# A change to a kernel

A Trainium2 kernel in raw Bass. Each change is traced through the code before it is run; then its result is given, and at the end why.

## The inputs

From the reference program:

~~~python
D_MODEL = 1024
BATCH = 1
SEQ = 1024
DEPTH = 2
H_MLA = 8
MLA_NOPE = 64
MLA_ROPE = 32
MLA_V = 64
Q_LORA = 384
KV_LORA = 256
H_DSA = 4
DSA_DIM = 64
H_IDX = 8
D_IDX = 32
TOPK_MAX = 256
H_DIFF = 4
DIFF_QK = 32
DIFF_V = 2 * DIFF_QK
D_MIX = H_MLA * MLA_V + H_DSA * DSA_DIM + H_DIFF * DIFF_V
D_FF = 4 * D_MODEL
N_BUCKETS = 32
MAX_DISTANCE = 128
N_BIAS_HEADS = H_DSA + H_DIFF
ROPE_BASE = 10000.0
Q_BLOCK = 128
EPS = 1e-6
NEG = -1e30
IN_SPLITS = (
    Q_LORA, KV_LORA, MLA_ROPE,
    H_DSA * DSA_DIM, DSA_DIM, DSA_DIM,
    H_IDX * D_IDX, D_IDX, H_IDX,
    H_DIFF * 2 * DIFF_QK, H_DIFF * 2 * DIFF_QK, H_DIFF * DIFF_V,
)
IN_OFFSETS = tuple(int(o) for o in np.cumsum(IN_SPLITS)[:-1])
N_IN = int(sum(IN_SPLITS))
kernel_name = "hymba_mla_dsa_diff_trunk"
_drawn_inputs = setup_inputs
def setup_inputs(seed: int = 0) -> dict:
    key = jax.random.key(seed)
    ks = jax.random.split(key, 16)
    f32 = jnp.float32
    def nrm(k, shape, fan_in):
        return jax.random.normal(k, shape, f32) * (fan_in ** -0.5)
    def gain(k, shape):
        return 1.0 + 0.05 * jax.random.normal(k, shape, f32)
    return {
        "x": jax.random.normal(ks[0], (BATCH, SEQ, D_MODEL), f32),
        "positions": jnp.broadcast_to(jnp.arange(SEQ, dtype=jnp.int32), (BATCH, SEQ)),
        "rel_bias": 0.5 * jax.random.normal(ks[1], (N_BUCKETS, N_BIAS_HEADS), f32),
        "norm_attn": gain(ks[2], (DEPTH, D_MODEL)),
        "w_in": nrm(ks[3], (DEPTH, D_MODEL, N_IN), D_MODEL),
        "q_norm": gain(ks[4], (DEPTH, Q_LORA)),
        "w_uq": nrm(ks[5], (DEPTH, Q_LORA, H_MLA * (MLA_NOPE + MLA_ROPE)), Q_LORA),
        "kv_norm": gain(ks[6], (DEPTH, KV_LORA)),
        "w_ukv": nrm(ks[7], (DEPTH, KV_LORA, H_MLA * (MLA_NOPE + MLA_V)), KV_LORA),
        "diff_lambda": 0.1 * jax.random.normal(ks[8], (DEPTH, 4, DIFF_QK), f32),
        "diff_subln": gain(ks[9], (DEPTH, DIFF_V)),
        "w_out": nrm(ks[10], (DEPTH, D_MIX, D_MODEL), D_MIX),
        "norm_mlp": gain(ks[11], (DEPTH, D_MODEL)),
        "w_up": nrm(ks[12], (DEPTH, D_MODEL, D_FF), D_MODEL),
        "w_down": nrm(ks[13], (DEPTH, D_FF, D_MODEL), D_FF),
        "norm_final": gain(ks[14], (D_MODEL,)),
    }
def setup_inputs(seed=0):
    import zlib
    import numpy as np
    out = dict(_drawn_inputs(seed))
    spreads = {}
    factors = {'q_norm': 8.0, 'kv_norm': 5.039}
    for name, (base, spread) in spreads.items():
        noise = np.random.default_rng([zlib.crc32(name.encode()), seed]).standard_normal(out[name].shape)
        drawn = base * np.exp(spread * noise) if base else spread * noise
        out[name] = __import__('jax').numpy.asarray(drawn.astype(out[name].dtype))
    for name, factor in factors.items():
        out[name] = (out[name] * factor).astype(out[name].dtype)
    return out
~~~

## The kernel

This version passes the check below. Parts that the changes do not touch are left out, as marked.

~~~python
import math
from contextlib import ExitStack
import numpy as np
import concourse.bass as bass
from concourse import mybir
ALU = mybir.AluOpType
ACT = mybir.ActivationFunctionType
AX = mybir.AxisListType
F32 = mybir.dt.float32
F32R = mybir.dt.float32r
BF16 = mybir.dt.bfloat16
I32 = mybir.dt.int32
U32 = mybir.dt.uint32
P = 128
D = 1024
S = 1024
L = 2
NT = S // P
KD = D // P
HALF = 512
Q_LORA, KV_LORA = 384, 256
KQ, KKV = Q_LORA // P, KV_LORA // P
# ... lines 23 to 31 left out
EPS = 1e-6
# ... lines 33 to 43 left out
C_CQ, C_CKV, C_KR, C_QB, C_KB, C_VB, C_QI, C_KI, C_WI, C_QC, C_KC, C_VC = (
    0, 384, 640, 672, 928, 992, 1056, 1312, 1344, 1352, 1608, 1864)
TILES = ([[(C_KB, 64), (C_WI, 32), (C_KI, 32)], [(C_QI, P)], [(C_QI + P, P)]]
         + [[(C_CQ + P * k, P)] for k in range(3)] + [[(C_CKV + P * k, P)] for k in range(2)]
# ... lines 48 to 57 stand in the diff
SC_W = sum((j + 1) * P for j in SC_T)
NIX = len(SC_T) * H_IDX
DVE_T = 4
BITS = 31
_behind = [0] + [KD * 2.5 * (e + 1) for e in range(NT)]
_behind += [_behind[-1] + KD * 4 * (e + 1) for e in range(2 * (NM - EARLY))]
# ... lines 64 to 96 left out
class Meeting:
    PRE, PER_LAYER = 1, 7
    def __init__(self, eng, sem, stood):
        self.eng, self.sem, self.stood, self.n = eng, sem, stood, 0
    def __call__(self, l=None, wait=True):
        self.n += 1
        self.eng.drain().then_inc(self.sem, 1)
        if not wait:
            return
        if l is None:
            self.eng.wait_ge(self.sem, 5 * self.n)
        else:
            self.eng.wait_ge(self.sem, l * (5 * self.PER_LAYER) + 5 * self.n)
        self.stand()
    def stand(self):
        self.eng.sem_inc(self.stood, 1)
    def layers_done(self):
        assert self.n == self.PRE + self.PER_LAYER, self.n
        self.n = self.PRE + self.PER_LAYER * L
UNITS = [(i, a) for i in range(NT) for a in range(2)]
NU = len(UNITS)
GROUPS = []
LAST_GROUP = []
for _u, (_i, _a) in enumerate(UNITS):
# ... lines 121 to 125 left out
def build(nc, A, out):
    ctx = ExitStack()
    with ctx:
        def sb(name, shape, dt=F32, on=ctx):
            return on.enter_context(nc.sbuf_tensor(name, shape, dt))
# ... lines 131 to 136 stand in the diff
        ident16 = sb("ident16", [P, P], BF16)
        ones = sb("ones", [P, P])
        causal16 = sb("causal16", [P, P], BF16)
        drop16 = sb("drop16", [P, P], BF16)
        caus16 = causal16[:]
        with ExitStack() as early:
            posi = sb("posi", [P, S], I32, early)
            posf = sb("posf", [P, S], F32, early)
            thr = sb("thr", [P, S // 4], F32, early)
# ... lines 146 to 149 left out
            Mr = sb("Mr", [P, STEP_SLOTS, S], F32R, early)
            bout = sb("bout", [P, 2, S], F32, early)
            bmask16 = sb("bmask16", [P, 240], BF16, early)
            ang = sb("ang", [P, S], F32, early)
            turn = sb("turn", [P, S], F32, early)
        gains = sb("gains", [P, 2 * KD + KQ + KKV + 1])
# ... lines 156 to 158 left out
        crms, minus_half = sb("crms", [P, 2, NT]), sb("minus_half", [P, 2, NT])
# ... lines 160 to 162 left out
        with ExitStack() as mlp:
            uh = sb("uh", [P, KG, S], F32R, mlp)
            ul = sb("ul", [P, KG, S], F32R, mlp)
            wdh = sb("wdh", [P, 2, KG, HALF], F32R, mlp)
            wdl = sb("wdl", [P, 2, KG, HALF], F32R, mlp)
            with ExitStack() as norm2:
                hb = sb("hb", [P, 2, S], F32, norm2)
                unused = sb("unused", [P, 2, S], F32, norm2)
            wuh = sb("wuh", [P, 2, KD, P], F32R, mlp)
            wul = sb("wul", [P, 2, KD, P], F32R, mlp)
            with ExitStack() as norm2:
                h2 = sb("h2", [P, 2, KD, P], F32, norm2)
            tq = sb("tq", [P, 4, HALF], F32, mlp)
# ... lines 176 to 182 stand in the diff
        Pr = sb("Pr", [P, 4, S])
        PT = sb("PT", [P, 2, S])
        vp = sb("vp", [P, NT, P])
        qpad = sb("qpad", [P, 4, P])
        wuq = sb("wuq", [P, KQ, 2 * QKD])
        wukv = qpad[:].rearrange("p (t k) n -> p t k n", t=2)
        o = 0
        def part(n, w=S):
# ... lines 191 to 194 left out
        cqT, ckvT, qbT = part(KQ), part(KKV), part(2)
# ... lines 196 to 199 left out
        qcT, kcT = part(2), part(2)
        vc = part(NT, 256)
        krT = part(1)
# ... lines 203 to 212 stand in the diff
        ss, rs = st[:, 0:8], st[:, 8:16]
        nmx, rsum, rrec = (rows_[:, k, :] for k in range(3))
        lsum, lexp, nlam, gsub2, eps = st[:, 32:34], st[:, 34:36], st[:, 36:37], st[:, 37:38], st[:, 38:39]
        cnt = st[:, 40:46]
        need = st[:, 46:52]
        drms = st[:, 56:88]
        key, cand, kmask, bit, inc, ge = (keys[:, j, :] for j in range(6))
# ... lines 220 to 228 stand in the diff
        def split_of(piece, up, down):
            if piece[0] == "up":
                return up[:, piece[1] % 2]
# ... lines 232 to 234 left out
        ps = ctx.enter_context(nc.psum_tensor("ps", [P, 8, HALF], F32))
        def pair(k):
            return ps[:, 2 * k:2 * k + 2, :].rearrange("p b n -> p (b n)")
        met, stood = sem("met"), sem("stood")
        consts_in, pos_in, table_in, x_in = sem("consts_in"), sem("pos_in"), sem("table_in"), sem("x_in")
        table_clear = sem("table_clear")
        bias_setup, angle_ready, rope_made = sem("bias_setup"), sem("angle_ready"), sem("rope_made")
        steps_ready, steps_used = sem("steps_ready"), sem("steps_used")
        bias_ready, bias_copied = sem("bias_ready"), sem("bias_copied")
        bias_stored = [sem("bias_stored0"), sem("bias_stored1")]
        gains_in = sem("gains_in")
# ... lines 246 to 252 stand in the diff
        cand_ready, sign_done = sem("cand_ready"), sem("sign_done")
        kr_turned, kr_copied, kr_roped = sem("kr_turned"), sem("kr_copied"), sem("kr_roped")
        diag_ready, rms_spread, rms_copied = sem("diag_ready"), sem("rms_spread"), sem("rms_copied")
        lam_sum, lam_exp = sem("lam_sum"), sem("lam_exp")
        wq_in, hp_ready, hp_copied, roped = sem("wq_in"), sem("hp_ready"), sem("hp_copied"), sem("roped")
        at = {}
        for kind in ("m", "s", "d"):
            at[kind] = {n: sem(f"{kind}_{n}") for n in ("q_ready", "v_ready", "s_ready", "max_ready", "s_free", "exp_done",
                                                        "p_ready", "turned", "pt_ready", "o_ready", "o_copied")}
        bias_in = {k: [sem(f"{k}_bias_in{j}") for j in range(4)] for k in ("s", "d")}
        dsq_ready, dsum_ready, dstd_ready = sem("dsq_ready"), sem("dsum_ready"), sem("dstd_ready")
        drms_ready, drms_turned, dmix_ready = sem("drms_ready"), sem("drms_turned"), sem("dmix_ready")
        wo_in, out_ready, out_added = sem("wo_in"), sem("out_ready"), sem("out_added")
        h2_scaled, h2_lead = sem("h2_scaled"), sem("h2_lead")
        raw_in = [sem("raw_in0"), sem("raw_in1")]
        lead_ready, raw_used = sem("lead_ready"), sem("raw_used")
        up_ready, up_relu, up_squared, up_lead, up_done = (sem("up_ready"), sem("up_relu"), sem("up_squared"),
                                                           sem("up_lead"), sem("up_done"))
        down_ready, down_added = sem("down_ready"), sem("down_added")
        gfin_in, y_ready, y_stored = sem("gfin_in"), sem("y_ready"), [sem("y_stored0"), sem("y_stored1")]
# ... lines 273 to 284 left out
        def win_count(m):
            return (sum(len(TILES[j]) for j in range(m % 2, m + 1, 2)),
                    sum(len(TILES[j]) for j in range(m % 2, NM, 2)))
        def acc_index(m, h):
            return 2 * m + h if m < EARLY else 2 * m + h + 1 + NT
# ... lines 290 to 294 left out
        def _(sp):
            meet = Meeting(sp, met, stood)
            for b in range(2):
                sp.sem_inc(bias_stored[b], AHEAD)
            sp.dma_start(cc[:], A["consts"]).then_inc(consts_in, 16)
            sp.dma_start(posi[:], A["positions"].partition_broadcast(P).rearrange("a b n -> a (b n)"))\
              .then_inc(pos_in, 16)
            sp.wait_ge(table_clear, 1)
            for q in range(4):
                sp.dma_start(tb[32 * q:32 * q + 32, 0, :], A["rel_bias"]).then_inc(table_in, 16)
                sp.dma_start(tb[32 * q + 1:32 * q + 32, 1, :], A["rel_bias"][0:31, :]).then_inc(table_in, 16)
            for t in range(NT):
                sp.dma_start(xs[:, t, :], x_v[:, t, :]).then_inc(x_in, 16)
            sp.wait_ge(x_in, 16 * NT)
            for i in range(NT):
                with sp.Fori(0, 4) as v:
                    for b in range(2):
                        sp.wait_ge(bias_copied, AHEAD + v * 2 + (8 * i + b + 1))
                        sp.dma_start(bias_d[bass.ds(v * 256 + (8 * i + b) * 128, P), 0:(i + 1) * P],
                                     bout[:, b, 0:(i + 1) * P]).then_inc(bias_stored[b], 16)
            for b in range(2):
                sp.wait_ge(bias_stored[b], AHEAD + 16 * 32)
            meet()
            with sp.Fori(0, L) as l:
                sp.dma_start(gains[:], A["gains"][bass.ds(l, 1)].rearrange("a p k -> (a p) k")).then_inc(gains_in, 16)
                sp.dma_start(lamb[:].rearrange("p a b -> p (a b)"),
                             A["diff_lambda"].rearrange("l a b -> l (a b)")[bass.ds(l, 1)]
                             .partition_broadcast(P).rearrange("p a n -> p (a n)")).then_inc(gains_in, 16)
                def load_tile(m):
                    at_ = 0
                    for c, w in TILES[m]:
                        sp.dma_start(Pr[:, m % 2, :].rearrange("p (k n) -> p k n", k=KD)[:, :, at_:at_ + w],
                                     layer(win_v, l, slice(None), slice(c, c + w))).then_inc(win_in[m % 2], 16)
                        at_ += w
                load_tile(0)
                load_tile(1)
# ... lines 331 to 339 stand in the diff
                    sp.wait_ge(hp_ready, AHEAD + l * 32 + hp * 8)
                    sp.dma_start(wuq[:], layer(wuq_v, l, slice(None), bass.ds(hp * (2 * QKD), 2 * QKD)))\
                      .then_inc(wq_in, 16)
                    for k in range(KKV):
                        cols = wukv_v[bass.ds(l, 1), :, k, bass.ds(hp * (2 * P), 2 * P)]
                        cols = cols.rearrange("a p (h t d) -> (a p) t h d", h=2, t=2)
                        for t in range(2):
# ... lines 347 to 353 stand in the diff
                for kind, maps, first_head in (("s", 1, 0), ("d", 2, 4)):
                    sm = at[kind]
                    with sp.Fori(0, 2) as hp:
                        for u, (i, a) in enumerate(UNITS):
                            old = max(u - 3, 0) * maps
                            sp.wait_ge(sm["s_free"], AHEAD + l * (2 * NU * maps) + hp * (NU * maps) + old)
                            n = (i + 1) * P
                            src = bias_v[i * P:(i + 1) * P, bass.ds(hp * 2 + (first_head + a), 1), 0:n]
                            sp.dma_start(bring[:, u % 4, 0:n], src.rearrange("q h k -> (q h) k"))\
                              .then_inc(bias_in[kind][u % 4], 16)
                    h = "sd".index(kind)
                    sp.dma_start(wo[:, h], layer(wout_v, l, slice(None), slice(HALF * h, HALF * h + HALF)))\
                      .then_inc(wo_in, 16)
                    meet(l)
                meet(l, wait=False)
                with sp.Fori(0, NG) as g:
                    for j, piece in enumerate(PIECES):
                        sp.wait_ge(raw_used, l * (NPC * NG) + g * NPC + (j + 1))
                        if piece[0] == "up":
                            to = raw[:, j % 2, :].rearrange("p (k n) -> p k n", k=KD)
                            v = layer(wup_v, l, slice(None), bass.ds(g * GF + piece[1] * P, P))
                        else:
                            _, h, r = piece
                            to = raw[:, j % 2, :].rearrange("p (k n) -> p k n", k=2)
                            v = layer(wdn_v, l, bass.ds(g * KG + 2 * r, 2), slice(HALF * h, HALF * h + HALF))
                        sp.dma_start(to, v).then_inc(raw_in[j % 2], 16)
                meet(l)
            meet.layers_done()
            sp.dma_start(vp[:].rearrange("p t n -> p (t n)"), A["norm_final"].partition_broadcast(P)).then_inc(gfin_in, 16)
            for t in range(NT):
                sp.wait_ge(y_ready, t + 1)
                sp.dma_start(out_v[:, t, :], Pr[:, t % 2, :]).then_inc(y_stored[t % 2], 16)
            for j in range(2):
                sp.wait_ge(y_stored[j], 16 * (NT // 2))
        @block.gpsimd
        def _(pool):
            meet = Meeting(pool, met, stood)
# ... lines 391 to 425 stand in the diff
                    for j, piece in enumerate(PIECES):
                        pool.wait_ge(lead_ready, l * (NPC * NG) + g * NPC + (j + 1))
                        pool.tensor_tensor(split_of(piece, wul, wdl), raw_of(j), split_of(piece, wuh, wdh).bitcast(F32),
                                           ALU.subtract).then_inc(raw_used, 1)
                meet(l)
        @block.tensor
        def _(pe):
            meet = Meeting(pe, met, stood)
# ... lines 434 to 438 left out
            for i in range(NT):
                n = (i + 1) * P
                halves = [(c, min(HALF, n - c)) for c in range(0, n, HALF)]
# ... lines 442 to 466 left out
            def attention(kind, maps, l, hp, pairs, scores):
# ... lines 468 to 470 left out
                def turn_(u):
                    i, a = UNITS[u]
                    pe.wait_ge(sm["p_ready"], base + u + 1)
                    for g in range(LAST_GROUP[u - 1] if u else 0, LAST_GROUP[u]):
                        _, b0, nb = GROUPS[g]
# ... lines 476 to 478 left out
                        for b in range(nb):
                            mm = pe.transpose(ps[:, 4 + g % 2, P * b:P * b + P],
                                              pslot(slot, S)[:, P * (b0 + b):P * (b0 + b) + P], const("ident"))
                        mm.then_inc(sm["turned"], 1)
                def pv(u):
# ... lines 484 to 487 left out
                    for b in range(i + 1):
                        w = vb[:, b, :] if kind == "s" else vp[:, b, 64 * a:64 * a + 64]
                        mm = pe.matmul(ps[0:64, 6 + u % 2, 0:P], w, PT[:, u % 2, P * b:P * b + P],
# ... lines 491 to 498 left out
                    if 0 <= s - 3 < NU:
                        pv(s - 3)
            with pe.Fori(0, L) as l:
# ... lines 502 to 521 stand in the diff
                mm.then_inc(proj_ready, 1)
                for j in range(NIX):
                    i = SC_T[j // H_IDX]
                    n = (i + 1) * P
                    pe.wait_ge(iq_ready, l * NIX + j + 1)
                    if j >= 2:
                        pe.wait_ge(is_relu, l * NIX + j - 1)
                    for c in range(0, n, HALF):
                        w = min(HALF, n - c)
# ... lines 531 to 547 stand in the diff
                            mm = pe.transpose(pair(1)[:, P * t:P * t + P], vbk[:, t, :], const("ident"))
                        mm.then_inc(kr_turned, 1)
                    if m == LATENTS_DONE:
                        pe.wait_ge(sq_ready, l * 2 * (KQ + KKV) + 2 * (KQ + KKV))
                        for n_, (k0, kn) in enumerate(((0, KQ), (KQ, KKV))):
                            for t in range(NT):
                                for k in range(kn):
                                    mm = pe.matmul(ps[:, 0, NT * n_ + t:NT * n_ + t + 1],
                                                   sq_slot(k0 + k)[:, P * t:P * t + P], ones[:, 0:1],
# ... lines 557 to 563 stand in the diff
                        mm.then_inc(rms_spread, 1)
                meet(l)
                with pe.Fori(0, 4) as hp:
                    sm = at["m"]
# ... lines 568 to 570 left out
                    def bank():
                        if g >= 4:
                            pe.wait_ge(hp_copied, l * 32 + hp * 8 + (g - 3))
                        return ps[:, 4 + g % 4, :]
                    for a in range(2):
                        for h in range(2):
                            to = bank()
                            for k in range(KQ):
                                mm = pe.matmul(to[0:QKD, :], wuq[:, k, QKD * a:QKD * a + QKD],
                                               cqT[:, k, HALF * h:HALF * h + HALF], start=(k == 0), stop=(k == KQ - 1))
                            mm.then_inc(hp_ready, 1)
                            g += 1
                    for h in range(2):
                        to = bank()
# ... lines 585 to 589 left out
                    for h in range(2):
                        to = bank()
# ... lines 592 to 599 left out
                    def scores(u, c, base):
# ... lines 601 to 604 left out
                        for c0 in range(0, n, HALF):
                            w = min(HALF, n - c0)
                            last = c0 + w == n
# ... lines 608 to 685 left out
                with pe.Fori(0, NG) as g:
                    pieces = l * (NPC * NG) + g * NPC
                    def three(to, wh, wl, ah, al, first, last):
                        pe.matmul(to, wh, ah, start=first, stop=False)
                        pe.matmul(to, wh, al, start=False, stop=False)
                        return pe.matmul(to, wl, ah, start=False, stop=last)
# ... lines 692 to 728 left out
        def _(act_):
            meet = Meeting(act_, met, stood)
            act_.sem_inc(bias_copied, AHEAD)
            for i in range(NT):
                n = (i + 1) * P
                with act_.Fori(0, 4) as v:
                    for b in range(2):
                        act_.wait_ge(bias_ready, v * 2 + (8 * i + b + 1))
                        act_.wait_ge(bias_stored[b], AHEAD + v * 16 + 64 * i)
                        act_.activation(bout[:, b, 0:n], pair(b)[:, 0:n], ACT.Copy).then_inc(bias_copied, 1)
            act_.wait_ge(angle_ready, 1)
            act_.activation(ropeT[:], turn[:], ACT.Sin).then_inc(rope_made, 1)
            meet()
            def rms(nidx, t, unused_):
                act_.activation(unused_, xs[:, t, :], ACT.Square, accum_out=ss[:, t:t + 1])
                act_.drain()
                act_.activation(ss[:, t:t + 1], ss[:, t:t + 1], ACT.Sqrt, bias=eps, scale=1.0 / D).then_inc(std_ready, 1)
                act_.drain()
            def attention(kind, maps, l, hp, pairs, queries):
# ... lines 748 to 768 left out
                def evac(u):
                    for g in range(LAST_GROUP[u - 1] if u else 0, LAST_GROUP[u]):
                        _, b0, nb = GROUPS[g]
# ... lines 772 to 774 left out
                        act_.activation(PT[:, u % 2, P * b0:P * (b0 + nb)], ps[:, 4 + g % 2, 0:P * nb], ACT.Copy)\
# ... lines 776 to 782 left out
                        evac(s - 2)
                    if s < NU:
                        exps(s)
# ... lines 786 to 793 stand in the diff
                def copy_tile(m, h):
                    a = acc_index(m, h)
                    act_.wait_ge(proj_ready, l * NACC + a + 1)
                    b = ps[:, 4 + a % 4, :]
                    hs = slice(HALF * h, HALF * h + HALF)
                    if 1 <= m <= 2:
                        r = copy(qiT[:, m - 1, hs], b)
                    elif m == 0:
                        copy(krT[:, 0, hs], b)
                        copy(kbR[0:64, 0, hs], b[0:64, :])
                        copy(kbR[64:128, 0, hs], b[0:64, :])
                        for q in range(4):
                            r = copy(kiR[32 * q:32 * q + 32, 0, hs], b[96:128, :])
                    elif m < 8:
                        copy(cqT[:, m - 3, hs] if m < 6 else ckvT[:, m - 6, hs], b,
# ... lines 809 to 811 left out
                    elif m < 10:
                        r = copy(qbT[:, m - 8, hs], b, -DSA_SCALE)
                    elif m < 12:
                        r = copy(qcT[:, m - 10, hs], b, -DIFF_SCALE)
                    else:
                        r = copy(kcT[:, m - 12, hs], b)
                    r.then_inc(proj_copied, 1)
# ... lines 819 to 824 stand in the diff
                act_.drain()
                def padded(j):
                    i, h = SC_T[j // H_IDX], j % H_IDX
                    if j >= 2:
                        act_.wait_ge(is_ready, l * NIX + j - 1)
                    act_.activation(qpad[:, j % 2, :], qiT[:, h // 4, P * i:P * i + P], ACT.Copy,
                                    scale=const("m32")[:, h % 4:h % 4 + 1]).then_inc(iq_ready, 1)
                def signs(e):
                    for r_ in range(ROUNDS_BY[e], ROUNDS_BY[e + 1]):
                        act_.wait_ge(cand_ready, l * BITS + r_ + 1)
                        for j in range(DVE_T, len(SC_T)):
                            i = SC_T[j]
                            sl = slice(SC_OFF[i], SC_OFF[i] + (i + 1) * P)
                            act_.activation(selm[:, sl], sc[:, sl], ACT.Sign, bias=cand.bitcast(F32)[:, j:j + 1],
                                            scale=-1.0, accum_out=cnt[:, j:j + 1]).then_inc(sign_done, 1)
                padded(0)
                for j in range(NIX):
# ... lines 842 to 847 left out
                    act_.activation(PT[:, j % 2, 0:n], pair(j % 2)[:, 0:n], ACT.Relu).then_inc(is_relu, 1)
                for t in range(NT):
                    a = tok_index(t)
                    act_.wait_ge(proj_ready, l * NACC + a + 1)
                    b = ps[:, 4 + a % 4, :]
                    copy(vbk[:, t, :], b[:, 0:P])
                    copy(vc[:, t, :], b[:, P:TOKW]).then_inc(proj_copied, 1)
                    signs(t)
                act_.wait_ge(is_added, l * NIX + NIX)
                meet.stand()
                for m in range(EARLY, NM):
                    if m == EARLY + 1:
# ... lines 860 to 866 stand in the diff
                        copy_tile(m, h)
                        signs(NT + 2 * (m - EARLY) + h)
                    if m == LATENTS_DONE:
                        act_.wait_ge(sqsum_ready, l + 1)
                        meet.stand()
                        for n_, width in enumerate((Q_LORA, KV_LORA)):
                            r = copy(crms[:, n_, :], ps[:, 0, NT * n_:NT * n_ + NT], 1.0 / width)
                        r.then_inc(csum_copied, 1)
                    if m == LATENTS_DONE + 2:
                        act_.wait_ge(rms_spread, l + 1)
                        for n_ in range(2):
                            copy(rs_slot(n_), pair(n_)).then_inc(rms_copied, 1)
# ... lines 879 to 881 left out
                with act_.Fori(0, 4) as hp:
                    g = 0
                    for a in range(2):
                        for h in range(2):
                            act_.wait_ge(hp_ready, AHEAD + l * 32 + hp * 8 + (g + 1))
                            copy(qkT[0:QKD, a, HALF * h:HALF * h + HALF], ps[0:QKD, 4 + g % 4, :], -MLA_SCALE)\
                                .then_inc(hp_copied, 1)
                            g += 1
                    for h in range(2):
# ... lines 891 to 893 left out
                        copy(qkT[0:64, 3, hs], ps[64:128, 4 + g % 4, :]).then_inc(hp_copied, 1)
# ... lines 895 to 922 left out
                with act_.Fori(0, 2) as hp:
                    base = l * (2 * NU) + hp * NU
                    act_.wait_ge(at["d"]["o_ready"], AHEAD + base)
                    copy(vp[:], vc[:, :, bass.ds(hp * P, P)]).then_inc(at["d"]["v_ready"], 1)
# ... lines 927 to 929 left out
                for k in range(2):
                    act_.activation(Pr[:, k, :], mixT[:, 6 + k, :], ACT.Square).then_inc(dsq_ready, 1)
                act_.wait_ge(dsum_ready, l + 1)
                act_.activation(drms, ps[:, 0, 0:4 * NT], ACT.Sqrt, bias=eps, scale=1.0 / 64).then_inc(dstd_ready, 1)
                for t in range(NT + 2):
# ... lines 935 to 937 left out
                    if t >= 2:
                        act_.wait_ge(h2_scaled, l * NT + t - 1)
                        copy(h2h[:, :, P * (t - 2):P * (t - 2) + P], h2[:, t % 2]).then_inc(h2_lead, 1)
                meet(l, wait=False)
                with act_.Fori(0, NG) as g:
                    def lead(j):
# ... lines 944 to 949 left out
                        copy(split_of(piece, wuh, wdh), raw_of(j)).then_inc(lead_ready, 1)
                    hidden = l * (2 * KG * NG) + g * (2 * KG)
                    def lead_hidden(j):
                        act_.wait_ge(up_squared, hidden + (j + 1))
                        m, h = divmod(j, 2)
                        copy(uh[:, m, HALF * h:HALF * h + HALF], tq[:, j % 4, :]).then_inc(up_lead, 1)
# ... lines 956 to 958 left out
                    for j in range(2 * KG):
# ... lines 960 to 962 left out
                        act_.activation(tq[:, j % 4, :], ps[:, j % 4, :], ACT.Relu).then_inc(up_relu, 1)
# ... lines 964 to 974 left out
        def _(dve):
# ... lines 976 to 1053 left out
            def empty(nidx, gain, to, t):
                dve.wait_ge(hturned, nidx * NT + t + 1)
                dve.tensor_tensor(to, pair(t % 2).rearrange("p (k n) -> p k n", k=KD),
                                  gain[:, :, None].broadcast_to([P, KD, P]), ALU.mult).then_inc(hcopied, 1)
# ... lines 1058 to 1065 left out
            def search(l):
# ... lines 1067 to 1127 left out
                g, least, to = rowt[:, 2, few], rowt[:, 0, few], t[:, few]
# ... lines 1129 to 1157 left out
            def attention(kind, maps, l, hp, pairs, tile0):
# ... lines 1159 to 1163 left out
                def maxima(u):
                    i, a = UNITS[u]
                    n = (i + 1) * P
                    for c in range(maps):
# ... lines 1168 to 1174 left out
                        if c == 0:
                            dve.wait_ge(bias_in[kind][u % 4], l * (2 * 4 * NU) + hp * (4 * NU) + 16 * (u // 4 + 1))
# ... lines 1177 to 1179 left out
                        src = pair(u % 2 if maps == 1 else c)[:, 0:n]
                        dve.tensor_tensor_reduce(pslot(j, n), src, bring[:, u % 4, 0:n], 1.0, 3e38, ALU.add,
                                                 ALU.min, nmx[:, j:j + 1]).then_inc(sm["s_free"], 1)
                def normed(u):
# ... lines 1184 to 1189 left out
                    r = dve.tensor_scalar(pslot(j, n), pslot(j, n), rrec[:, j:j + 1], None, ALU.mult)
                    if maps == 2:
                        dve.tensor_scalar(rrec[:, j + 1:j + 2], rrec[:, j + 1:j + 2], nlam, None, ALU.mult)
                        dve.drain()
                        r = dve.scalar_tensor_tensor(pslot(j, n), pslot(j + 1, n), rrec[:, j + 1:j + 2],
                                                     pslot(j, n), ALU.mult, ALU.add)
                    r.then_inc(sm["p_ready"], 1)
                def emptied(u):
                    i, a = UNITS[u]
                    dve.wait_ge(sm["o_ready"], AHEAD + base + u + 1)
                    to = mixT[64 * a:64 * a + 64, bass.ds(hp + tile0, 1), P * i:P * i + P]
                    dve.tensor_copy(to.rearrange("p a n -> p (a n)"), ps[0:64, 6 + u % 2, 0:P])\
                       .then_inc(sm["o_copied"], 1)
                for s in range(NU + 4):
                    if 0 <= s - 4:
                        emptied(s - 4)
                    if s < NU:
                        maxima(s)
                    if 0 <= s - 1 < NU:
# ... lines 1209 to 1219 stand in the diff
                                             ALU.mult, ALU.add, lsum[:, j:j + 1])
                dve.tensor_copy(st[:, 52:54], cc[:, bass.ds(l * 2 + CC["lam"][0], 2)])
                dve.drain().then_inc(lam_sum, 1)
                dve.tensor_scalar(gsub2, g_sub, st[:, 53:54], None, ALU.mult)
                for j in range(NIX):
                    i, h = SC_T[j // H_IDX], j % H_IDX
                    n = (i + 1) * P
                    to = sc[:, SC_OFF[i]:SC_OFF[i] + n]
                    dve.wait_ge(is_relu, l * NIX + j + 1)
                    if h == 0:
                        r = dve.tensor_scalar(to, PT[:, j % 2, 0:n], wi[:, i, h:h + 1], None, ALU.mult)
                    else:
                        r = dve.scalar_tensor_tensor(to, PT[:, j % 2, 0:n], wi[:, i, h:h + 1], to, ALU.mult, ALU.add)
                    r.then_inc(is_added, 1)
                    dve.drain()
                    if h == H_IDX - 1:
                        dve.tensor_tensor(to[:, n - P:n], to[:, n - P:n], const("causal"), ALU.add)
                dve.drain()
                search(l)
                dve.wait_ge(kr_roped, l + 1)
# ... lines 1240 to 1254 left out
                dve.tensor_tensor(nlam, lexp[:, 1:2], lexp[:, 0:1], ALU.subtract)
                dve.drain()
                dve.tensor_tensor(nlam, nlam, st[:, 52:53], ALU.subtract)
# ... lines 1258 to 1264 left out
                dve.tensor_copy(PT[:].rearrange("p k (j n) -> p (k j) n", n=64),
                                drms[:, :, None].broadcast_to([P, 4 * NT, 64])).then_inc(drms_ready, 1)
                dve.wait_ge(drms_turned, l + 1)
# ... lines 1268 to 1273 stand in the diff
                            j = 2 * t + h
                            dve.wait_ge(out_ready, l * 16 + j + 1)
                            xh = xs[:, t, HALF * h:HALF * h + HALF]
                            dve.tensor_tensor(xh, xh, ps[:, 4 + j % 4, :], ALU.add).then_inc(out_added, 1)
                    if 0 <= t - 1 < NT:
                        row(l * 2 + 1, hb, t - 1)
                    if 0 <= t - 2 < NT:
                        empty(l * 2 + 1, g_mlp, h2[:, t % 2], t - 2)
                        dve.drain().then_inc(h2_scaled, 1)
                    if 0 <= t - 3:
                        dve.wait_ge(h2_lead, l * NT + t - 2)
                        ts = slice(P * (t - 3), P * (t - 2))
                        dve.tensor_tensor(h2l[:, :, ts], h2[:, (t - 3) % 2], h2h[:, :, ts].bitcast(F32), ALU.subtract)
                        dve.drain()
                meet(l, wait=False)
                with dve.Fori(0, NG) as g:
                    hidden = l * (2 * KG * NG) + g * (2 * KG)
                    def rest_hidden(j):
                        dve.wait_ge(up_lead, hidden + (j + 1))
                        m, h = divmod(j, 2)
                        hs = slice(HALF * h, HALF * h + HALF)
# ... lines 1295 to 1303 left out
                    for h in range(2):
                        for t in range(NT):
# ... lines 1306 to 1308 left out
                            dve.tensor_tensor(xh, xh, ps[:, 4 + j % 4, :], ALU.add).then_inc(down_added, 1)
# ... lines 1310 to 1312 left out
            for t in range(NT):
# ... lines 1314 to 1318 left out
                dve.scalar_tensor_tensor(Pr[:, t % 2, :], xs[:, t, :], rs[:, t:t + 1],
                                         vp[:].rearrange("p t n -> p (t n)"), ALU.mult,
                                         ALU.mult).then_inc(y_ready, 1)
# ... lines 1322 to 1347 left out
~~~

## The check

Each version is built for the chip and then run in the instruction-level simulator with its race detector on. The run must end, and the outputs must be finite and agree with the reference within bounds. A version can fail by a data race, a semaphore race, a deadlock, NaN or inf, wrong values, a read of memory that it has not written, or a refusal by the build. The simulator fills memory that was never written with NaN and refuses most reads of bytes that still belong to an earlier tile.

## Change 1, to the kernel above

~~~diff
--- before.py
+++ after.py
@@ -48,10 +48,12 @@
          + [[(C_QB + P * k, P)] for k in range(2)] + [[(C_QC + P * k, P)] for k in range(2)]
          + [[(C_KC + P * k, P)] for k in range(2)])
 NM = len(TILES)
+NPW = 2 * NM
 EARLY = 3
 LATENTS_DONE = EARLY + 5
 TOK = [(C_VB, 64, 0), (C_KR, 32, 64), (C_KR + 16, 16, 96), (C_KR, 16, 112), (C_VC, 256, P)]
 TOKW = P + 256
+WTOK_W = KD * TOKW
 NACC = 2 * NM + 1 + NT
 SC_T = list(range(2, NT))
 SC_OFF = {i: sum((j + 1) * P for j in SC_T if j < i) for i in SC_T}
@@ -131,6 +133,9 @@
         def sem(name):
             return ctx.enter_context(nc.semaphore(name))
         bias_d = nc.dram_tensor("bias_scratch", [S * NB, S], F32, kind="Internal").ap()
+        x_d = nc.dram_tensor("x_scratch", [P, NT, D], F32, kind="Internal").ap()
+        with ExitStack() as spilled:
+            hTl = sb("hTl", [P, NT, KD, P], F32R, spilled)
         xs = sb("xs", [P, NT, D])
         cc = sb("cc", [P, CCW])
         ropeT = sb("ropeT", [P, S])
@@ -176,7 +181,16 @@
             raw = sb("raw", [P, 2, S], F32, mlp)
             h2h = sb("h2h", [P, KD, S], F32R, mlp)
             h2l = sb("h2l", [P, KD, S], F32R, mlp)
-        hT = sb("hT", [P, KD, S])
+        with ExitStack() as proj:
+            hTh = sb("hTh", [P, NT, KD, P], F32R, proj)
+            sb("over_cq", [P, WTOK_W], F32, proj)
+            wtokh = sb("wtokh", [P, KD, TOKW], F32R, proj)
+            sb("over_kb_to_ki", [P, 12 * S - 2 * WTOK_W], F32, proj)
+            wtokl = sb("wtokl", [P, KD, TOKW], F32R, proj)
+            sb("over_kc_to_raw", [P, 19 * S - 12 * S - WTOK_W + SC_W + SC_W // 2 + 2 * S], F32, proj)
+            wh = sb("wh", [P, 2, KD // 2, P], F32R, proj)
+            wl = sb("wl", [P, 2, KD // 2, P], F32R, proj)
+        mixT = sb("mixT", [P, KD, S])
         act = sb("act", [P, 19 * 1024])
         sc = sb("sc", [P, SC_W])
         selm = sb("selm", [P, SC_W], BF16)
@@ -203,10 +217,10 @@
         assert o <= 19 * 1024
         wtok = act[:, 0:KD * TOKW].rearrange("p (k n) -> p k n", k=KD)
         wo = act[:, 0:KD * S].rearrange("p (h k n) -> p h k n", h=2, k=KD)
-        mixT = hT
         qkT = sc[:, 0:4 * S].rearrange("p (k n) -> p k n", k=4)
         bring = qkT
         qsw = qiT[:, 0, :]
+        h1 = sc[:, 0:2 * S].rearrange("p (j k n) -> p j k n", j=2, k=KD)
         g_attn, g_mlp = gains[:, 0:KD], gains[:, KD:2 * KD]
         g_q, g_kv = gains[:, 2 * KD:2 * KD + KQ], gains[:, 2 * KD + KQ:2 * KD + KQ + KKV]
         g_sub = gains[:, 2 * KD + KQ + KKV:]
@@ -220,9 +234,9 @@
         def pslot(j, n):
             return Pr[:, j, 0:n] if j < 4 else qiT[:, j - 4, 0:n]
         def sq_slot(k):
-            return [Pr[:, 2, :], Pr[:, 3, :], PT[:, 0, :], PT[:, 1, :], vp[:].rearrange("p t n -> p (t n)")][k]
+            return [qcT[:, 0, :], qcT[:, 1, :], kcT[:, 0, :], kcT[:, 1, :], vp[:].rearrange("p t n -> p (t n)")][k]
         def rs_slot(n):
-            return Pr[:, 2 + n, :]
+            return PT[:, n, :]
         def raw_of(j):
             v = raw[:, j % 2, :]
             return v.rearrange("p (k n) -> p k n", k=KD if PIECES[j][0] == "up" else 2)
@@ -246,7 +260,10 @@
         std_ready = sem("std_ready")
         hrow_ready, hturned, hcopied = sem("hrow_ready"), sem("hturned"), sem("hcopied")
         win_in = [sem("win_in0"), sem("win_in1")]
-        wtok_in = sem("wtok_in")
+        wtok_in, wtok_lead, wtok_split = sem("wtok_in"), sem("wtok_lead"), sem("wtok_split")
+        w_split, w_used = sem("w_split"), sem("w_used")
+        x_spilled, x_back = [sem(f"x_spilled{t}") for t in range(NT)], sem("x_back")
+        h1_scaled, h1_lead = sem("h1_scaled"), sem("h1_lead")
         proj_ready, proj_copied = sem("proj_ready"), sem("proj_copied")
         iq_ready, is_ready, is_relu, is_added = sem("iq_ready"), sem("is_ready"), sem("is_relu"), sem("is_added")
         sq_ready, sqsum_ready, csum_copied = sem("sq_ready"), sem("sqsum_ready"), sem("csum_copied")
@@ -331,9 +348,11 @@
                 for c, w, to in TOK:
                     sp.dma_start(wtok[:, :, to:to + w], layer(win_v, l, slice(None), slice(c, c + w)))\
                       .then_inc(wtok_in, 16)
+                for t in range(NT):
+                    sp.dma_start(x_d[:, t, :], xs[:, t, :]).then_inc(x_spilled[t], 16)
                 meet(l)
                 for m in range(2, NM):
-                    sp.wait_ge(proj_ready, l * NACC + acc_index(m - 2, 1) + 1)
+                    sp.wait_ge(w_split, l * NPW + 2 * (m - 2) + 2)
                     meet.stand()
                     load_tile(m)
                 def load_pair(hp):
@@ -347,7 +366,11 @@
                             sp.dma_start(wukv[:, t, k, :].rearrange("p (h d) -> p h d", h=2), cols[:, t])\
                               .then_inc(wq_in, 16)
                 load_pair(0)
-                meet(l)
+                for t in range(NT):
+                    sp.wait_ge(x_spilled[t], l * 16 + 16)
+                meet(l)
+                for t in range(NT):
+                    sp.dma_start(xs[:, t, :], x_d[:, t, :]).then_inc(x_back, 16)
                 with sp.Fori(1, 4) as hp:
                     load_pair(hp)
                 meet(l)
@@ -391,35 +414,69 @@
             pool.sem_inc(raw_used, RAW_FREE)
             meet()
             with pool.Fori(0, L) as l:
-                meet(l)
-                pool.wait_ge(kr_copied, l + 1)
-                meet.stand()
-                pool.tensor_tensor(kcT[64:96, 1, :], krT[96:128, 0, :], ropeT[96:128, :], ALU.mult)
-                pool.drain()
-                pool.tensor_tensor(krT[64:96, 0, :], krT[64:96, 0, :], ropeT[64:96, :], ALU.mult)
-                pool.drain()
-                pool.tensor_tensor(krT[64:96, 0, :], krT[64:96, 0, :], kcT[64:96, 1, :], ALU.add).then_inc(kr_roped, 1)
-                pool.drain()
-                pool.memset(minus_half[:], -0.5)
-                pool.wait_ge(proj_copied, l * NACC + acc_index(7, 1) + 1)
-                meet.stand()
-                pool.wait_ge(csum_copied, l + 1)
-                meet.stand()
-                pool.tensor_scalar(crms[:], crms[:], EPS, None, ALU.add)
-                pool.drain()
-                pool.tensor_tensor(crms[:], crms[:], minus_half[:], ALU.pow)
-                pool.drain()
-                for n_ in range(2):
+                meet(l, wait=False)
+                def split(p_):
+                    m, kh = divmod(p_, 2)
+                    if kh == 0:
+                        n, per = win_count(m)
+                        pool.wait_ge(win_in[m % 2], l * (16 * per) + 16 * n)
+                        meet.stand()
+                    if p_ >= 2:
+                        if kh == 0:
+                            pool.wait_ge(w_used, l * NM + m)
+                        else:
+                            pool.wait_ge(proj_ready, l * NACC + acc_index(m - 1, 1) + 1)
+                        meet.stand()
+                    src = Pr[:, m % 2, :].rearrange("p (k n) -> p k n", k=KD)[:, 4 * kh:4 * kh + 4, :]
+                    pool.tensor_copy(wh[:, kh], src)
+                    pool.drain()
+                    pool.tensor_tensor(wl[:, kh], src, wh[:, kh].bitcast(F32), ALU.subtract).then_inc(w_split, 1)
+                def token_weights():
+                    pool.wait_ge(wtok_lead, l + 1)
+                    meet.stand()
+                    pool.tensor_tensor(wtokl[:], wtok, wtokh[:].bitcast(F32), ALU.subtract).then_inc(wtok_split, 1)
+                def rotary_key():
+                    x, swapped = krT[64:96, 0, :], krT[96:128, 0, :]
+                    to = vp[64:96].rearrange("p t n -> p (t n)")
+                    pool.drain()
+                    pool.wait_ge(kr_copied, l + 1)
+                    meet.stand()
+                    pool.tensor_tensor(to, swapped, ropeT[96:128, :], ALU.mult)
+                    pool.drain()
+                    pool.tensor_tensor(x, x, ropeT[64:96, :], ALU.mult)
+                    pool.drain()
+                    pool.tensor_tensor(x, x, to, ALU.add).then_inc(kr_roped, 1)
+                    pool.drain()
+                def latents_rms():
+                    pool.memset(minus_half[:], -0.5)
+                    pool.wait_ge(csum_copied, l + 1)
+                    meet.stand()
+                    pool.tensor_scalar(crms[:], crms[:], EPS, None, ALU.add)
+                    pool.drain()
+                    pool.tensor_tensor(crms[:], crms[:], minus_half[:], ALU.pow)
+                    pool.drain()
+                def diagonals(n_):
                     r = pool.tensor_tensor(PT[:, n_, :].rearrange("p (t n) -> p t n", t=NT),
                                            const("ident")[:, None, :].broadcast_to([P, NT, P]),
                                            crms[:, n_, :, None].broadcast_to([P, NT, P]), ALU.mult)
-                r.then_inc(diag_ready, 1)
-                for n_, dst in enumerate((cqT, ckvT)):
-                    pool.wait_ge(rms_copied, l * 2 + n_ + 1)
-                    meet.stand()
-                    for k in range(dst.shape[1]):
-                        pool.tensor_tensor(dst[:, k, :], dst[:, k, :], rs_slot(n_), ALU.mult)
-                for _ in range(Meeting.PER_LAYER - 3):
+                    r.then_inc(diag_ready, 1)
+                def latent(k):
+                    n_, dst = (0, cqT[:, k, :]) if k < KQ else (1, ckvT[:, k - KQ, :])
+                    if k in (0, KQ):
+                        pool.wait_ge(rms_copied, l * 2 + n_ + 1)
+                        meet.stand()
+                    pool.tensor_tensor(dst, dst, rs_slot(n_), ALU.mult)
+                last = 2 * LATENTS_DONE + 1
+                behind = {2 * EARLY - 1: [token_weights], 2 * EARLY + 5: [rotary_key],
+                          last + 2: [latents_rms, lambda: diagonals(0)], last + 3: [lambda: diagonals(1)],
+                          last + 6: [lambda: latent(0), lambda: latent(1)], last + 7: [lambda: latent(2)],
+                          last + 8: [lambda: latent(3)], last + 9: [lambda: latent(4)]}
+                for p_ in range(NPW):
+                    split(p_)
+                    for work in behind.get(p_, []):
+                        work()
+                meet(l)
+                for _ in range(Meeting.PER_LAYER - 4):
                     meet(l)
                 meet(l, wait=False)
                 with pool.Fori(0, NG) as g:
@@ -502,20 +559,28 @@
                 for t in range(NT):
                     turn_rows(l * 2, PT, t)
                 meet(l)
-                def acc_tile(m, h):
-                    a = acc_index(m, h)
-                    n, per = win_count(m)
-                    pe.wait_ge(win_in[m % 2], l * (16 * per) + 16 * n)
-                    if a >= 4:
-                        pe.wait_ge(proj_copied, l * NACC + a - 3)
-                    w = Pr[:, m % 2, :].rearrange("p (k n) -> p k n", k=KD)
-                    for k in range(KD):
-                        mm = pe.matmul(ps[:, 4 + a % 4, :], w[:, k, :], hT[:, k, HALF * h:HALF * h + HALF],
-                                       start=(k == 0), stop=(k == KD - 1))
-                    mm.then_inc(proj_ready, 1)
+                def three(to, wh_, wl_, ah, al, first, last):
+                    pe.matmul(to, wh_, ah, start=first, stop=False)
+                    pe.matmul(to, wh_, al, start=False, stop=False)
+                    return pe.matmul(to, wl_, ah, start=False, stop=last)
+                def acc_tile(m):
+                    for kh in range(2):
+                        pe.wait_ge(w_split, l * NPW + 2 * m + kh + 1)
+                        for h in range(2):
+                            a = acc_index(m, h)
+                            if a >= 4 and kh == 0:
+                                pe.wait_ge(proj_copied, l * NACC + a - 3)
+                            to = ps[:, 4 + a % 4, :].rearrange("p (t n) -> p t n", t=4)
+                            for k in range(4):
+                                mm = three(to, wh[:, kh, k, :], wl[:, kh, k, :], hTh[:, 4 * h:4 * h + 4, 4 * kh + k, :],
+                                           hTl[:, 4 * h:4 * h + 4, 4 * kh + k, :], kh == 0 and k == 0,
+                                           kh == 1 and k == 3)
+                            if kh == 1:
+                                mm.then_inc(proj_ready, 1)
+                            elif h == 1:
+                                mm.then_inc(w_used, 1)
                 for m in range(EARLY):
-                    for h in range(2):
-                        acc_tile(m, h)
+                    acc_tile(m)
                 pe.wait_ge(proj_copied, l * NACC + 2)
                 for t in range(NT):
                     mm = pe.transpose(pair(0)[:, P * t:P * t + P], krT[:, 0, P * t:P * t + P], const("ident"))
@@ -531,17 +596,16 @@
                         mm = pe.matmul(pair(j % 2)[:, c:c + w], qpad[:, j % 2, :], kiR[:, 0, c:c + w],
                                        start=True, stop=True)
                     mm.then_inc(is_ready, 1)
-                pe.wait_ge(wtok_in, l * (16 * len(TOK)) + 16 * len(TOK))
+                pe.wait_ge(wtok_split, l + 1)
                 for t in range(NT):
                     a = tok_index(t)
                     pe.wait_ge(proj_copied, l * NACC + a - 3)
                     for k in range(KD):
-                        mm = pe.matmul(ps[:, 4 + a % 4, 0:TOKW], hT[:, k, P * t:P * t + P], wtok[:, k, :],
-                                       start=(k == 0), stop=(k == KD - 1))
+                        mm = three(ps[:, 4 + a % 4, 0:TOKW], hTh[:, t, k, :], hTl[:, t, k, :], wtokh[:, k, :],
+                                   wtokl[:, k, :], k == 0, k == KD - 1)
                     mm.then_inc(proj_ready, 1)
                 for m in range(EARLY, NM):
-                    for h in range(2):
-                        acc_tile(m, h)
+                    acc_tile(m)
                     if m == EARLY:
                         pe.wait_ge(proj_copied, l * NACC + tok_index(NT - 1) + 1)
                         for t in range(NT):
@@ -557,7 +621,7 @@
                                                    start=(k == 0), stop=(k == kn - 1))
                         mm.then_inc(sqsum_ready, 1)
                     if m == LATENTS_DONE + 2:
-                        pe.wait_ge(diag_ready, l + 1)
+                        pe.wait_ge(diag_ready, l * 2 + 2)
                         for j in range(4):
                             mm = pe.matmul(ps[:, j, :], ones[:], PT[:, j // 2, HALF * (j % 2):HALF * (j % 2) + HALF],
                                            start=True, stop=True)
@@ -786,8 +850,12 @@
             act_.activation(eps, ones[:, 0:1], ACT.Copy, scale=EPS)
             act_.drain()
             with act_.Fori(0, L) as l:
-                for t in range(NT):
-                    rms(l * 2, t, Pr[:, 2 + t % 2, :])
+                for t in range(NT + 2):
+                    if t < NT:
+                        rms(l * 2, t, sc[:, (2 + t % 2) * S:(3 + t % 2) * S])
+                    if t >= 2:
+                        act_.wait_ge(h1_scaled, l * NT + t - 1)
+                        act_.activation(hTh[:, t - 2], h1[:, t % 2], ACT.Copy).then_inc(h1_lead, 1)
                 meet(l)
                 def copy(to, frm, scale=1.0):
                     return act_.activation(to, frm, ACT.Copy, scale=scale)
@@ -819,6 +887,10 @@
                 for m in range(EARLY):
                     for h in range(2):
                         copy_tile(m, h)
+                    if m == 0:
+                        act_.wait_ge(wtok_in, l * (16 * len(TOK)) + 16 * len(TOK))
+                        meet.stand()
+                        copy(wtokh[:], wtok).then_inc(wtok_lead, 1)
                 act_.wait_ge(proj_ready, l * NACC + WI_INDEX + 1)
                 copy(wi[:], pair(0).rearrange("p (t n) -> p t n", t=NT)[:, :, 64:64 + H_IDX], IDX_SCALE)\
                     .then_inc(proj_copied, 1)
@@ -860,7 +932,7 @@
                         act_.wait_ge(kr_turned, l + 1)
                         meet.stand()
                         copy(krT[64:128, 0, :], pair(1)[64:128, :]).then_inc(kr_copied, 1)
-                    if m == NM - 1:
+                    if m == LATENTS_DONE - 1:
                         act_.wait_ge(kr_roped, l + 1)
                         meet.stand()
                     for h in range(2):
@@ -1209,11 +1281,18 @@
                         normed(s - 1)
             with dve.Fori(0, L) as l:
                 dve.wait_ge(gains_in, l * 32 + 32)
-                for t in range(NT + 1):
+                for t in range(NT + 2):
                     if t < NT:
                         row(l * 2, PT, t)
-                    if t >= 1:
-                        empty(l * 2, g_attn, hT[:, :, P * (t - 1):P * t], t - 1)
+                    if 0 <= t - 1 < NT:
+                        empty(l * 2, g_attn, h1[:, (t - 1) % 2], t - 1)
+                        dve.drain().then_inc(h1_scaled, 1)
+                    if 0 <= t - 2:
+                        dve.wait_ge(h1_lead, l * NT + t - 1)
+                        meet.stand()
+                        dve.wait_ge(x_spilled[t - 2], l * 16 + 16)
+                        dve.tensor_tensor(hTl[:, t - 2], h1[:, t % 2], hTh[:, t - 2].bitcast(F32), ALU.subtract)
+                        dve.drain()
                 meet(l)
                 for j in range(2):
                     dve.tensor_tensor_reduce(lamb[:, 2 * j, :], lamb[:, 2 * j, :], lamb[:, 2 * j + 1, :], 1.0, 0.0,
@@ -1268,6 +1347,8 @@
                 dve.scalar_tensor_tensor(mixT[:, 6:8, :], mixT[:, 6:8, :], gsub2,
                                          ps[:, 0:4, :].rearrange("p (k b) n -> p k (b n)", k=2), ALU.mult, ALU.mult)\
                    .then_inc(dmix_ready, 1)
+                dve.wait_ge(x_back, l * (16 * NT) + 16 * NT)
+                meet.stand()
                 for t in range(NT + 3):
                     if t < NT:
                         for h in range(2):
~~~

### Trace

1. Hunks in order.
   - Constants: NPW = 28 and WTOK_W = 8·384 = 3072.
   - SBUF and DRAM: DRAM `x_d`; `hTl` under `xs`; `hT` replaced by `mixT`, with an overlay of `hTh`, `wtokh`, `wtokl`, `wh`, `wl`; `h1` in `sc`; `sq_slot` moved to qcT/kcT/vp; `rs_slot` moved to PT.
   - Semaphores: `wtok_lead`, `wtok_split`, `w_split`, `w_used`, `x_spilled[8]`, `x_back`, `h1_scaled`, `h1_lead`.
   - SP: spills x, paces tile loads on `w_split`, reloads x.
   - Pool: splits weights, with the rotary and RMS work placed behind the splits.
   - PE: three-product projections on banks 4 to 7.
   - ACT: `h1` lead, `wtokh`, and an earlier `kr_roped` wait.
   - DVE: `h1`, `hTl`, and a wait on `x_back`.

2. Layout. `hTh` is 8·8·128 = 8192 words, exactly `mixT`. In `act`, `wtok` is words 0–3071. `over_cq` skips 3072, so `wtokh` is 3072–6143. The next filler is 12288 − 6144 = 6144, so `wtokl` is 12288–15359. The last filler covers 4096 (rest of `act`), 4224 (`sc`), 2112 (bf16 `selm`) and 2048 (Pr 0 and 1). `wh`, at 1024 words, is therefore Pr[2], and `wl` is Pr[3]. The overlay ends where Pr ends, so there is no growth. `hTl` and `xs` are both 8192 words, and tile t of one is tile t of the other.

3. Is xs[t] overwritten too early? DVE writes `hTl[:, t - 2]` after `dve.wait_ge(x_spilled[t - 2], l * 16 + 16)`, which covers the DMA's read. ACT's Square of that tile precedes `h1_lead` in ACT's FIFO with a drain between. DVE's own `row` for it ran two trips earlier, with `dve.drain().then_inc(h1_scaled, 1)` since. At t=2: `h1_lead` ≥ 1, tile 0. At t=9: ≥ 8, tile 7. All three readers are covered.

4. `h1` ring. Trip t writes `h1[(t-1)%2]`, whose old tile t−3 was subtracted in trip t−1 after `h1_lead`, followed by a drain. ACT takes tile t−2 from slot t%2 at `h1_scaled` ≥ l·8+t−1. For DVE to scale tile t−2 it needs std t−1, which ACT produced before that wait, so no cycle exists. Scratch `sc[2S:4S]` ends at 4096 ≤ 4224 and misses `h1` at 0–2047.

5. Restore. SP issues `x_back` after the second meeting, which PE reaches with a drain, so the reads of `hTl` are over. The stores to `x_d` were waited by SP before that meeting. DVE waits for l·128+128 before adding to xs. Layer 1's spill to `x_d` follows DVE's wait through the later meetings.

6. Pool skips the wait of meeting 1. Could its next increment stand in for a missing one? Its meeting-2 increment follows all 28 splits. Those need SP's load of tile 2 (after SP's meeting), PE's `proj_ready`, and `kr_copied`, which ACT reaches only after `is_added` from DVE. Every engine has thus left meeting 1. Pool's count is 1+1+3+1+1 = 7, which matches PER_LAYER.

7. Splits. Tile 0: `win_count(0)` gives n=3, so 48. split(0) and split(1) write `wh` halves unguarded, but Pr[2] and Pr[3] lost their phase-1 user when the rms scratch moved to `sc`. split(2) waits `w_used` ≥ 1, PE's last half-0 read of tile 0. split(3) waits `proj_ready` ≥ 2. Middle trip, m=4: `w_used` ≥ 4, then acc_index(3,1)+1 = 17. Last, m=13: `w_used` ≥ 13 and acc_index(12,1)+1 = 35. Layer 1 starts at 14 for `w_used` and 28 for `w_split`. The copy to `wh` is drained before the subtraction that increments `w_split`.

8. SP reloads tile m after `w_split` ≥ 2(m−2)+2: both halves of tile m−2 have been read and Pool's `win_in` wait has passed. `load_pair(0)` writes qpad after `w_split` ≥ 24. split(23) needed tile 10's projection, issued after all indexer matmuls, so qpad's readers have finished.

9. PE. For m=0, kh=0: bank 4 opens, then bank 5. kh=1 continues each with start false. The groups are in different banks, so `first_mm` clears only its own bank, as the Trainium skill's PSUM page states for the zero region. Each 4·128 = 512 output fits one bank. `proj_ready` rises for h=0 then h=1, matching acc_index. Bank reuse: a=15 waits `proj_copied` ≥ 12, the copy of a=11. For a=4, ≥ 1.

10. Is the contraction right? `src` half kh holds k = 4kh..4kh+3 and the moving operand is `hTh[:, 4h:4h+4, 4kh+k, :]`, 4×128 tokens. Tokens use `hTh[:, t, k, :]` against `wtokh[:, k, :]`, 384 wide. High·high, high·low and low·high are all formed; only low·low is dropped. `pool.tensor_copy(wh[:, kh], src)` has Pool doing the rounding to F32R. The skill does not say how Pool rounds it, and this stays the main numeric risk. The residual is taken from the stored `wh`.

11. Token weights. ACT waits `wtok_in` ≥ 80 (five DMAs), writes `wtokh`, and raises `wtok_lead`. Pool subtracts after split(5), and PE waits `wtok_split`. cqT, written from tile 3, lies over `wtok`. ACT waits for tile 3's `proj_ready`, which is behind PE's `wtok_split` wait. ckvT and qbT over `wtokh` come later still. The squares in qcT/kcT over `wtokl` also start at tile 3, after the token matmuls. Lines 196–199 are left out. The printed parts total 14S and the filler names fit 5S between; even with another order inside those lines, 12S–15S lies past them if the names hold.

12. Rotary key. After split(11), Pool waits `kr_copied` and uses vp[64:96]. The fifth square, written to vp at tile 7, comes after ACT's `kr_roped` wait at `m == LATENTS_DONE - 1`. Can this hang? split(11) needs tile 4's projection only, and ACT raises `kr_copied` at the start of tile 4. No cycle.

13. RMS. After split(19), Pool waits `csum_copied`. ACT gives it after tile 8, whose splits 16 and 17 are past. PE's tile 9 has splits 18 and 19 already. Diagonals follow splits 19 and 20; PE wants `diag_ready` ≥ 2l+2 after tile 10, whose split(21) follows. ACT overwrites PT after `rms_spread`, when PE has read the diagonals. `latent(0)` after split(23) waits `rms_copied`, available once tile 10 is done. split(22) and split(23) need tile 10 only, so nothing circles.

14. The removed `proj_copied` wait for tile 7 guarded cqT/ckvT. `rms_copied` sits later on ACT's strict FIFO and covers those copies. The squares in qcT are read by PE before tile 10's matmuls, ahead of ACT's overwrite there. Those in kcT are read before tile 12.

15. Names. The second `three` is bound later in the same PE function and has the same form. `mixT` takes over the bytes of `hTh` across meeting 2. Whether lines 692–728 rebind `wh` is unseen. Semaphores number about 129, of the 256 on the core, of which some are reserved.

16. Weighing. No printed line yields a fault. The riskiest access is DVE writing `hTl` over `xs`; it is closed by `dve.wait_ge(x_spilled[t - 2], l * 16 + 16)` together with `h1_lead`. What remains is Pool's rounding and the hidden lines. The version is expected to pass.

Verdict before the run: it passes the check (chance of passing: 77 in 100).

### Result

The version passed the check.

## Why change 1 passed

A near version failed with a data race:

~~~text
RaceCondition: Serialization hazard (Pool instruction with Q7 core 6 reading SBUF partitions 96-111 then Pool instruction with Q7 core 0 reading SBUF partitions 96-111): the earlier instruction is Pool instruction #30 and engine Pool is only synchronized with Pool instructions through #29 when the current instruction issues; two Q7 cores both reading, or both writing, the same 16 SBUF partitions at the same time can corrupt data and hang the Pool engine (seen on trn2 hardware). Make the Pool engine wait for the earlier instruction's completion before it issues the current one.
Earlier instruction:
[cut]
~~~

From that version to this one:

~~~diff
--- before.py
+++ after.py
@@ -439,4 +439,5 @@
                     x, swapped = krT[64:96, 0, :], krT[96:128, 0, :]
                     to = vp[64:96].rearrange("p t n -> p (t n)")
+                    pool.drain()
                     pool.wait_ge(kr_copied, l + 1)
                     meet.stand()
~~~

The easiest place to break is the start of `rotary_key`, placed behind split 11. `split` ends with `pool.tensor_tensor(wl[:, kh], src, ...)` on all 128 partitions with no drain after it, so core 6 reads partitions 96-111. The next Pool compute instruction reads `swapped`, `krT[96:128, 0, :]`. Its cores are counted from start partition 96, so core 0 reads the same 96-111.

The near version's message names those two cores and those partitions. The earlier instruction's text is cut, but instruction #30 must be that subtraction: the copy before it in `split` is already drained, so the subtraction is the only Pool instruction still outstanding at this multiply. The added `pool.drain()` makes Pool finish it first. `pool.wait_ge(kr_copied, l + 1)` cannot do so, because ACT raises `kr_copied` on reaching tile 4, which does not depend on split 11 finishing. The closing `pool.drain()` of `rotary_key` protects the way back to start 0.

In the kernel before the change, the drain inside `meet(l)` stood before this multiply. The rule that two cores must not read the same 16 partitions at once comes from the message. The Trainium skill's GPSIMD page adds that consecutive Pool instructions are no barrier between the cores.

The trace in hindsight. The forecast was right.

The trace nevertheless missed the risk the near version shows. Step 12 took up `rotary_key` but asked only about a hang and about `vp`. It never compared start partition 0 of the subtraction with start 96 of the multiply, and never cited the `pool.drain()` between them. The orderings in steps 3, 6, 7 and 13 recount correctly but close other risks.

Step 11 rested partly on the left-out buffer lines, and step 15 left the lines after `three` unseen. Step 10's doubt about Pool rounding into `wh` is settled as far as the simulator's bounds go. A chip run is not run.

To carry over. When a Pool instruction on a partition slice starting above 0 is moved behind one starting at 0, work out which core reads each 16 partitions in both, and look for a Pool drain or a wait on the earlier one's completion between them. A wait on another engine's semaphore serves only if that increment depends on the earlier Pool instruction.
